# Two-layer hybrid attention trunk with convolutional feed-forward and adaptive layer norm

A Trainium2 kernel in Tile, and a series of changes to it. Each change is traced through the code, then its result is given.

The kernel runs two layers over 256 tokens of width 2048: forget-gate attention, then sliding-window attention, each followed by a convolutional feed-forward block. `stream` loads weight chunks into `wp` tiles, splits each into an `F32R` high part (scalar copy) and low part (vector subtraction) in `hl`, and queues the three-product matmuls as `go` calls that trail the loads by two. Matmuls accumulate in eight PSUM banks of `psp`, and generators held in `post` and `bg` evacuate them a step at a time. A further generator, `ada_vector`, computes the modulation columns and gates at a pace set by `ada["rate"]`. The framework derives waits from tile accesses, and slots of a tag pass on in code order.

## The inputs

The reference program's inputs, by name, type and shape:

~~~text
x: float32 [1, 256, 2048]
c: float32 [1, 2048]
positions: int32 [1, 256]
fox_w_in: float32 [1, 2048, 6160]
fox_b_f: float32 [1, 16]
fox_w_o: float32 [1, 2048, 2048]
swa_w_in: float32 [1, 2048, 2560]
swa_sinks: float32 [1, 32]
swa_w_o: float32 [1, 2048, 2048]
ada_w: float32 [2, 2048, 12288]
ada_b: float32 [2, 12288]
ffn_w_up: float32 [2, 2048, 11264]
ffn_conv_w: float32 [2, 3, 11264]
ffn_conv_b: float32 [2, 11264]
ffn_w_down: float32 [2, 5632, 2048]
ln_mix_g: float32 [2, 2048]
ln_mix_b: float32 [2, 2048]
ln_ffn_g: float32 [2, 2048]
ln_ffn_b: float32 [2, 2048]
~~~

## The kernel

This version passes the check below. Parts that the changes do not touch are left out, as marked.

~~~python
import math
from contextlib import ExitStack
import numpy as np
import concourse.bass as bass
import concourse.tile as tile
from concourse import mybir
from concourse._compat import with_exitstack
F32 = mybir.dt.float32
F32R = mybir.dt.float32r
I32 = mybir.dt.int32
AF = mybir.ActivationFunctionType
ALU = mybir.AluOpType
AX = mybir.AxisListType
P = 128
D = 2048
S = 256
NT = S // P
KC = D // P
DEPTH = 2
FH = 16
FW = 2048
SQ = 32
SKV = 4
SG = SQ // SKV
DH2 = 64
DFF = 5632
CW = 3
ALPHA = (2.0 * DEPTH) ** 0.25
EPS = 1e-5
ROPE_DIM = 16
ROPE_THETA = 500000.0
NEG = -1.0e30
WB = 512
UK = 4
@with_exitstack
def hybrid_trunk(ctx: ExitStack, tc: tile.TileContext, a: dict, out: bass.AP):
# ... lines 37 to 40 left out
    cst = ctx.enter_context(tc.tile_pool(name="cst", bufs=1))
    wp = ctx.enter_context(tc.tile_pool(name="wp", bufs=10))
    hl = ctx.enter_context(tc.tile_pool(name="hl", bufs=4))
    gp = ctx.enter_context(tc.tile_pool(name="gp", bufs=30))
    tp = ctx.enter_context(tc.tile_pool(name="tp", bufs=4))
    sp = ctx.enter_context(tc.tile_pool(name="sp", bufs=4))
    psp = ctx.enter_context(tc.tile_pool(name="psp", bufs=8, space=bass.MemoryType.PSUM))
    def wtile(name="w"):
        return wp.tile([P, 2, WB], F32, tag="w", name=name)
    def gtile(name="g"):
        return gp.tile([P, 2, S], F32R, tag="g", name=name)
    def ttile(name="t"):
        return tp.tile([P, 2 * S], F32, tag="t", name=name)
    def bank(name="sm"):
        return psp.tile([P, 512], F32, tag="ps", name=name)
    def w_banks():
        return [bank("ws").rearrange("p (a s) -> p a s", a=2) for _ in range(2)]
    def x_banks():
        return [bank("xs") for _ in range(NT)]
    def mm(o, lhsT, rhs, start=False, stop=False, **kw):
        return nc.tensor.matmul(o, lhsT, rhs, start=start, stop=stop, **kw)
    def pin(ins, on=True):
        if on:
            tc.keep_in_program_order(ins)
    def split(h, l, src):
        nc.scalar.copy(h, src)
        nc.vector.tensor_tensor(l, src, f32(h), op=ALU.subtract)
    def split_v(h, l, src):
        nc.vector.tensor_copy(h, src)
        nc.vector.tensor_tensor(l, src, f32(h), op=ALU.subtract)
    rows0 = ttile("rows0").rearrange("p (a b) -> p a b", b=P)
    NADA = 6 * KC
# ... lines 73 to 75 left out
    ones = cst.tile([P, P], F32, name="ones")
    nc.gpsimd.memset(ones, 1.0)
    ident = cst.tile([P, P], F32, name="ident")
    nc.gpsimd.memset(ident, 0.0)
    nc.gpsimd.affine_select(out=ident, in_=ident, compare_op=ALU.not_equal, fill=1.0, base=0,
                            pattern=[[-1, P]], channel_multiplier=1)
    mask = cst.tile([P, 3, P], F32, name="mask")
# ... lines 83 to 87 left out
    sel = cst.tile([P, 2, FH], F32, name="sel")
    nc.gpsimd.memset(sel, 0.0)
    for j, bases in enumerate(((64, 96), (0, 32))):
        for b in bases:
            nc.gpsimd.affine_select(out=sel[:, j, :], in_=sel[:, j, :], compare_op=ALU.not_equal,
                                    fill=1.0, base=-b, pattern=[[-1, FH]], channel_multiplier=1)
    x = cst.tile([P, NT, D], F32, name="x")
    csil = tp.tile([KC, P], F32, tag="t", name="csil")
    nc.scalar.activation(csil, rows0[:KC, 0, :], AF.Silu)
    cact = cst.tile([P, KC], F32, name="cact")
    pt = bank()
    nc.tensor.transpose(pt[:, :KC], csil, ident[:KC, :KC])
    nc.vector.tensor_copy(cact, pt[:, :KC])
    cactp = cst.tile([P, KC], F32, name="cactp")
    nc.gpsimd.tensor_scalar_mul(cactp, cact, float(P))
    acol = cst.tile([P, DEPTH, NADA], F32, name="acol")
    pt = bank()
    nc.tensor.transpose(pt[:, :NADA], rows0[:NADA, 1, :], ident[:NADA, :NADA])
    nc.vector.tensor_copy(acol[:, 0, :], pt[:, :NADA])
    NF = 2 * DFF // P
    HR = ROPE_DIM // 2
    lcol = cst.tile([P, 4, DEPTH, KC], F32, name="lcol")
    ccol = cst.tile([P, DEPTH, CW + 1, NF], F32, name="ccol")
    sink = cst.tile([P, SQ], F32, name="sink")
    nsink = cst.tile([P, SQ], F32, name="nsink")
    sint = cst.tile([P, NT, HR], F32, name="sint")
    cost = cst.tile([P, NT, HR], F32, name="cost")
    def columns():
        r = ttile("rows").rearrange("p (a b) -> p a b", b=P)
        for l in range(1, DEPTH):
            nc.gpsimd.dma_start(r[:NADA, l, :], adab[l])
        for q, nm in enumerate(("ln_mix_g", "ln_mix_b", "ln_ffn_g", "ln_ffn_b")):
            nc.gpsimd.dma_start(r[q * 32:(q + 1) * 32, 0, :], a[nm].rearrange("l (r p) -> (l r) p", p=P))
        yield
        for l in range(1, DEPTH):
            pt = bank()
            nc.tensor.transpose(pt[:, :NADA], r[:NADA, l, :], ident[:NADA, :NADA])
            yield
            nc.vector.tensor_copy(acol[:, l, :], pt[:, :NADA])
        pt = bank()
        nc.tensor.transpose(pt[:, :P], r[:, 0, :], ident)
        yield
        nc.vector.tensor_copy(lcol.rearrange("p a b c -> p (a b c)"), pt[:, :P])
        for l in range(DEPTH):
            r = ttile("rows").rearrange("p (a b) -> p a b", b=P)
            for j in range(CW):
                nc.gpsimd.dma_start(r[:NF, j, :], a["ffn_conv_w"][l, j].rearrange("(r p) -> r p", p=P))
            nc.gpsimd.dma_start(r[:NF, CW, :], a["ffn_conv_b"][l].rearrange("(r p) -> r p", p=P))
            for _ in range(4):
                yield
            pt = bank()
            for j in range(CW + 1):
                nc.tensor.transpose(pt[:, j * NF:(j + 1) * NF], r[:NF, j, :], ident[:NF, :NF])
            yield
            nc.vector.tensor_copy(ccol[:, l].rearrange("p a b -> p (a b)"), pt[:, :(CW + 1) * NF])
    def rotary():
        nc.gpsimd.dma_start(sink, a["swa_sinks"][0].partition_broadcast(P))
        posr = tp.tile([NT, P], I32, tag="t", name="posr")
        nc.gpsimd.dma_start(posr, a["positions"].rearrange("b (t p) -> (b t) p", p=P))
        yield
        nc.vector.tensor_scalar_mul(nsink, sink, -1.0)
        posf = tp.tile([NT, P], F32, tag="t", name="posf")
        nc.vector.tensor_copy(posf, posr)
        yield
        pt = bank()
        nc.tensor.transpose(pt[:, :NT], posf, ident[:NT, :NT])
        yield
        posc = cst.tile([P, NT], F32, name="posc")
        nc.vector.tensor_copy(posc, pt[:, :NT])
        inv = [float(np.float32(ROPE_THETA ** (-2.0 * i / ROPE_DIM))) for i in range(HR)]
        ang = cst.tile([P, NT, HR], F32, name="ang")
        for i in range(HR):
            nc.vector.tensor_scalar_mul(ang[:, :, i], posc, inv[i])
        nturn = cst.tile([P, NT, HR], F32, name="nturn")
        nint = cst.tile([P, NT, HR], I32, name="nint")
        nc.vector.tensor_scalar_mul(nturn, ang, 1.0 / (2.0 * math.pi))
        nc.vector.tensor_copy(nint, nturn)
        nc.vector.tensor_copy(nturn, nint)
        c1 = 6.28125
        c2 = float(np.float32(np.floor((2 * math.pi - c1) * 2 ** 21) / 2 ** 21))
        c3 = 2 * math.pi - c1 - c2
        for cc in (c1, c2, c3):
            nc.vector.scalar_tensor_tensor(ang, nturn, -cc, ang, op0=ALU.mult, op1=ALU.add)
        PI = float(np.nextafter(np.float32(math.pi), np.float32(0)))
        nc.vector.tensor_scalar(ang, ang, PI, -PI, op0=ALU.min, op1=ALU.max)
        nc.vector.scalar_tensor_tensor(nturn, ang, -1.0, ang, op0=ALU.mult, op1=ALU.max)
        nc.vector.tensor_scalar(nturn, nturn, -1.0, 0.5 * math.pi, op0=ALU.mult, op1=ALU.add)
        yield
        nc.scalar.activation(sint, ang, AF.Sin)
        nc.scalar.activation(cost, nturn, AF.Sin)
    feeds, post, work = [], [], []
    def then(fn, alone=False):
        if alone:
            lone.add(fn)
        work.append(fn)
        if len(work) == 1 and not ahead[0]:
            settle()
    ahead = [0]
    def settle(left=0):
        while work and (ahead[0] > left or not left):
            f = work.pop(0)
            rest(f, *work)
            f()
    def rest(*items):
        n = 0
        for f in items:
            if f in lone:
                n = max(n, 2)
            if f in residuals:
                residuals[f]()
                n += 1
            elif f in weights:
                n += 1
            if n > 2 - (items[0] not in weights):
                return
    residuals, weights, lone, behind = {}, set(), set(), [0]
    def defer(gen):
        post.append(gen)
    def run_post():
        for g in list(post):
            if next(g, post) is post:
                post.remove(g)
    def flush():
        while post:
            run_post()
    def stream(wsrc, row0, col, ks, use):
        for kc in ks[::2]:
            r0 = (row0 + kc) * P
            w = wtile()
            pin(nc.sync.dma_start(w, wsrc[r0:r0 + 2 * P, col:col + WB].rearrange("(k p) f -> p k f", p=P)), False)
            h = hl.tile([P, 2, WB], F32R, tag="wh", name="wh")
            l = hl.tile([P, 2, WB], F32R, tag="wl", name="wl")
            pin(nc.scalar.copy(h, w), False)
            def go(kc=kc, h=h, l=l):
                ahead[0] -= 1
                run_post()
                use(kc, h, l)
                if feeds:
                    feeds.pop(0)()
                tick()
            def residual_(w=w, h=h, l=l, go=go):
                pin(nc.vector.tensor_tensor(l, w, f32(h), op=ALU.subtract), behind[0] > 0)
                behind[0] -= 1
                del residuals[go]
            ahead[0] += 1
            weights.add(go)
            residuals[go] = residual_
            work.append(go)
            settle(2)
    def x_mm(ps, kc, h, l, stat, last, first=0, ts=range(NT)):
        for t in ts:
            for i in range(2):
                xh, xl = stat(kc + i, t)
                mm(ps[t], xh, h[:, i, :], start=kc + i == first)
                mm(ps[t], xh, l[:, i, :])
                mm(ps[t], xl, h[:, i, :], stop=kc + i == last)
    def x_mm_end(ps, stat, nk, n):
        kept = []
        def use(kc, h, l):
            end = kc >= nk - 2 * n
            x_mm(ps, kc, h, l, stat, nk - 1, ts=(0,) if end else range(NT))
            if end:
                kept.append((kc, h, l))
            if kc + 2 >= nk:
                for e in kept:
                    x_mm(ps, *e, stat, nk - 1, ts=(1,))
        return use
    def w_mm(ps, kc, h, l, last=KC - 1, first=0):
        for i in range(2):
            for f in range(4):
                o = ps[f // 2][:, f % 2, :]
                wh, wl = h[:, i, f * P:(f + 1) * P], l[:, i, f * P:(f + 1) * P]
                mm(o, wh, hH[:, kc + i, :], start=kc + i == first and f % 2 == 0, skip_group_check=True)
                mm(o, wh, hL[:, kc + i, :], skip_group_check=True)
                mm(o, wl, hH[:, kc + i, :], stop=kc + i == last, skip_group_check=True)
    def x_stationary(wsrc, col, k0, nk, stat, end=0):
        ps = x_banks()
        use = x_mm_end(ps, stat, nk, end) if end else lambda kc, h, l: x_mm(ps, kc, h, l, stat, nk - 1)
        stream(wsrc, k0, col, list(range(nk)), use)
        return ps
    def w_stationary(wsrc, col):
        ps = w_banks()
        stream(wsrc, 0, col, list(range(KC)), lambda kc, h, l: w_mm(ps, kc, h, l))
        return ps
    bg = {"wait": [], "run": [], "n": 0, "at": 0, "gap": 1}
    def later(gens, lag=1):
        bg["wait"].extend((g, lag) for g in gens)
    def step():
        bg["n"] += 1
        for e in list(bg["run"]):
            e[1] += 1
            if e[1] % e[2] == 0 and next(e[0], bg) is bg:
                bg["run"].remove(e)
        if bg["wait"] and bg["n"] >= bg["at"]:
            g, lag = bg["wait"].pop(0)
            bg["at"] = bg["n"] + bg["gap"]
            if next(g, bg) is not bg:
                bg["run"].append([g, 0, lag])
    def drain():
        while bg["wait"] or bg["run"]:
            step()
    def tick():
        ada_tick()
        if not feeds:
            step()
    cols = {}
    gates = {}
    ada_list = [(0, 3), (0, 2), (0, 4), (0, 5), (1, 0), (1, 1), (1, 3), (1, 2), (1, 4), (1, 5)]
    ada = {"gen": None, "debt": 0.0, "rate": 0.0, "gate_free": True}
    held = []
    HELD = {}
    def ada_vector(l, v):
        row = v % 3 == 2
        if (l, v) in HELD and HELD[l, v]:
            q = [cst.tile([P, 512], F32, tag=f"ha{i}", name="ha") for i in range(4)]
            part = lambda c, n: q[c // 512][:, c % 512:c % 512 + n]
            step_ = 512
        else:
            acc = cst.tile([P, D], F32, tag="acc", name="acc")
            part = lambda c, n: acc[:, c:c + n]
            step_ = D // 2
        if row:
            nc.gpsimd.dma_start(acc, a["ada_b"][l, v * D:(v + 1) * D].partition_broadcast(P))
            yield
            yield
        for k in range(KC):
            for c in range(0, D, D // 2):
                w = wtile("wa").rearrange("p a f -> p (a f)")
                pin(nc.sync.dma_start(w, a["ada_w"][l, k * P:(k + 1) * P, v * D + c:v * D + c + D // 2]), False)
                for o in range(0, D // 2, step_):
                    ac, wo = part(c + o, step_), w[:, o:o + step_]
                    if k == 0 and not row:
                        pin(nc.vector.tensor_scalar_mul(ac, wo, cact[:, 0:1]), True)
                    else:
                        pin(nc.vector.scalar_tensor_tensor(ac, wo, (cactp if row else cact)[:, k:k + 1], ac,
                                                           op0=ALU.mult, op1=ALU.add), True)
                yield
        if row:
            while not ada["gate_free"]:
                yield
            ada["gate_free"] = False
            g = cst.tile([P, D], F32, tag="gate", name="gate")
            for j in range(D // 512):
                ps = bank()
                mm(ps, ones, acc[:, j * 512:(j + 1) * 512], start=True, stop=True)
                yield
                nc.scalar.activation(g[:, j * 512:(j + 1) * 512], ps, AF.Copy, bias=1.0, scale=1.0 / P)
            gates[l, v] = g
            return
        ps = []
        def sums():
            ps.append(bank())
            for k in range(KC):
                pin(mm(ps[0][:, k:k + 1], part(k * P, P), ones[:, 0:1], start=True, stop=True))
        def finish():
            cv = cst.tile([P, KC], F32, tag=f"cv{v}", name="cv")
            pin(nc.vector.scalar_tensor_tensor(cv, ps[0][:, :KC], 1.0 if v % 3 else 0.0,
                                               acol[:, l, v * KC:(v + 1) * KC], op0=ALU.add, op1=ALU.add), True)
            cols[l, v] = cv
        if (l, v) in HELD:
            held.append((sums, finish))
            ada["held"] = not HELD[l, v]
            ready_cols.add((l, v))
        else:
            tot = sp.tile([P, KC], F32, tag="tot", bufs=1, name="tot")
            for k in range(0, KC, 4):
                tb = bank()
                for j in range(4):
                    nc.tensor.transpose(tb[:, j * P:(j + 1) * P], part((k + j) * P, P), ident)
                yield
                for j in range(4):
                    o = tb[:, j * P:(j + 1) * P]
                    nc.scalar.activation(o, o, AF.Identity, accum_out=tot[:, k + j:k + j + 1])
            yield
            ps.append(tot)
            finish()
            ada["held"] = v == 4
    ready_cols = set()
    def release():
        for s_, _ in held:
            s_()
        for _, f_ in held:
            f_()
        held.clear()
        ada["held"] = False
    def ada_step():
        if ada["gen"] is None:
            if not ada_list or ada.get("held"):
                return
            ada["gen"] = ada_vector(*ada_list.pop(0))
        if next(ada["gen"], ada) is ada:
            ada["gen"] = None
    def ada_tick():
        ada["debt"] += ada["rate"]
        while ada["debt"] >= 1.0:
            ada["debt"] -= 1.0
            ada_step()
    def ada_need(l, v):
        while (l, v) not in cols and (l, v) not in gates and (l, v) not in ready_cols:
            ada_step()
    hpad = cst.tile([P, 2 * KC * S + 64], F32R, name="hH")
    hH = hL = None
    def place(o):
        nonlocal hH, hL
        hH, hL = (hpad[:, o + a * KC * S:o + (a + 1) * KC * S].rearrange("p (k s) -> p k s", s=S) for a in range(2))
    place(20)
    def mod_turn(k, n=1):
        ps = [bank() for _ in range(n)]
        os = []
        for j in range(2):
            o = ps[j % n][:, j // n * S:(j // n + 1) * S]
            for t in range(NT):
                nc.tensor.transpose(o[:, t * P:(t + 1) * P], x[:, t, (k + j) * P:(k + j + 1) * P], ident)
            os.append(o)
        return os
    def mod_pair(G, B, k, ps, fast=False, keep=False):
        tmp = ttile()
        if fast:
# ... lines 406 to 415 left out
        split(hH[:, k:k + 2, :], hL[:, k:k + 2, :], tmp.rearrange("p (j s) -> p j s", j=2))
    def hstat(kc, t):
        return hH[:, kc, t * P:(t + 1) * P], hL[:, kc, t * P:(t + 1) * P]
    def spin(o, n):
        for _ in range(n):
            pin(mm(o[:, :3 * P], ident, mask.rearrange("p a b -> p (a b)"), start=True, stop=True))
    def modulate(G, B, norm, o=None):
        def feed(k):
            if k % 4 == 0:
                norm(k // 4)
            mod_pair(G, B, k, mod_turn(k, 2), k < 4)
        feeds.extend([lambda k=k: feed(k) for k in range(0, KC, 2)])
        for _ in range(2):
            feeds.pop(0)()
        spin(o, 2)
    def opening(plan, proj, prep):
        widths = [1, 1, 2, 2, 2]
        for v in range(2):
            cols[0, v] = cst.tile([P, KC], F32, tag=f"cv{v}", name="cv")
        onpe = [range(1, KC, 4), ()] + [(KC - 1,)] * 3
        def products(w, c0, CB, kc, ps, first):
            nb = CB // P
            for c in range(2 * nb):
                mm(ps[:, c:c + 1], w[:, c // nb, c % nb * P:(c % nb + 1) * P], cact[:, kc:kc + 1],
                   start=c == 0 and first, stop=kc == KC - 1, skip_group_check=True)
        def totals(CB, acc, ps, first, last):
            nb = CB // P
            for c in range(2 * nb):
                mm(ps[:, c:c + 1], acc[:, c // nb, c % nb * P:(c % nb + 1) * P], ones[:, 0:1],
                   start=c == 0 and first, stop=last, skip_group_check=True)
        def sums(s_, c0, CB, acc, ps):
            QK = 512 // CB
            pe = onpe[s_]
            for kq in range(0, KC, QK):
                w = wp.tile([P, QK, 2, CB], F32, tag="w", name="wo")
# ... lines 451 to 469 left out
        accs = cst.tile([P, D], F32, tag="acc", name="oacc").rearrange("p (c v f) -> p c v f", c=2, v=2)
        pair = 0
        todos = [[(*it, part) for it in items for part in range(3)] for items in plan]
        for s_, todo in enumerate(todos):
# ... lines 474 to 479 left out
            CB = widths[s_] * 2 * P
# ... lines 481 to 507 left out
    stats = cst.tile([P, NT, D // 512, nc.vector.BN_STATS_DIM], F32, name="stats")
    mhalf = cst.tile([P, 1], F32, name="mhalf")
    nc.gpsimd.memset(mhalf, -0.5)
    moments = [None] * NT
    def residual(ps, d, gate, last):
        for t in range(NT):
# ... lines 514 to 517 left out
            if last:
# ... lines 519 to 522 left out
                if d == D // 512 - 1:
                    mv = sp.tile([P, 2], F32, tag="mv", name="mv")
                    nc.vector.bn_aggr(mv, stats[:, t].rearrange("p a b -> p (a b)"))
                    rs = sp.tile([P, 2], F32, tag="rs", name="rs")
# ... lines 527 to 530 left out
    def normalise(d):
        for t in range(NT):
            mu, rs, nm = moments[t]
            xs = x[:, t, d * 512:(d + 1) * 512]
            if t == 0:
                nc.scalar.activation(xs, xs, AF.Identity, scale=rs, bias=nm)
            else:
                nc.vector.tensor_scalar(xs, xs, mu, rs, op0=ALU.subtract, op1=ALU.mult)
    def ln_rows(name, l):
        gb, bb = [], []
        for c in range(0, D, D // 2):
            for b, nm in ((gb, "_g"), (bb, "_b")):
                w = wtile("ln")
                nc.sync.dma_start(w.rearrange("p a f -> p (a f)"), a[name + nm][l, c:c + D // 2].partition_broadcast(P))
                b += [w[:, 0, :], w[:, 1, :]]
        return gb, bb
    def affine(name, l, delay):
        for _ in range(delay):
            yield
        gb, bb = ln_rows(name, l)
        yield
        for d in range(D // 512):
            c = slice(d * 512, (d + 1) * 512)
            for t in range(NT):
                pin(nc.vector.scalar_tensor_tensor(x[:, t, c], x[:, t, c], ALPHA, gb[d], op0=ALU.mult, op1=ALU.mult))
                pin(nc.vector.scalar_tensor_tensor(x[:, t, c], bb[d], ALPHA, x[:, t, c], op0=ALU.mult, op1=ALU.add))
                yield
    def scaled():
        for d in range(D // 512):
            pin(nc.scalar.mul(x[:, :, d * 512:(d + 1) * 512], x[:, :, d * 512:(d + 1) * 512], ALPHA))
            yield
    def merged(l, v, lng, lnb, ll):
        sh, sc = cols[l, v], cols[l, v + 1]
        G = sp.tile([P, KC], F32, tag="G", name="G")
        B = sp.tile([P, KC], F32, tag="B", name="B")
        nc.vector.tensor_tensor(G, sc, lcol[:, lng, ll, :], op=ALU.mult)
        nc.vector.tensor_tensor(B, sc, lcol[:, lnb, ll, :], op=ALU.mult)
        nc.vector.tensor_tensor(B, B, sh, op=ALU.add)
        return G, B
    REGS = ((0, P), (P, 3 * P))
    def exps(S_ps, nm, ss, nskc=None):
        pr = f32(gtile("pr")).rearrange("p a b -> p (a b)")[:, :3 * P]
        for r, (b, e) in enumerate(REGS):
            mk = mask[:, 2:3, :] if r == 0 else (mask[:, 0::2, :] if nskc is None else mask[:, 1:3, :])
            nc.vector.tensor_tensor_reduce(pr[:, b:e].rearrange("p (a k) -> p a k", k=P),
                                           S_ps[:, b:e].rearrange("p (a k) -> p a k", k=P), mk, -1.0,
                                           -NEG if nskc is None else nskc, ALU.add, ALU.min, nm[:, r:r + 1])
        for r, (b, e) in enumerate(REGS):
            nc.scalar.activation(pr[:, b:e], pr[:, b:e], AF.Exp, bias=nm[:, r:r + 1], scale=-1.0,
                                 accum_out=ss[:, r:r + 1])
        return pr
    def probs(S_ps):
        nm, ss = (sp.tile([P, 2, 2], F32, tag=n, name=n)[:, 0, :] for n in ("nm", "ss"))
        pr = exps(S_ps, nm, ss)
        nc.vector.reciprocal(ss, ss)
        for r, (b, e) in enumerate(REGS):
            nc.scalar.mul(pr[:, b:e], pr[:, b:e], ss[:, r:r + 1])
        return pr
    def attend(scores, outputs):
        sps = bank("S")
        scores(sps)
        yield
        pr = probs(sps)
        yield
        pT = turned(pr)
        yield
        outputs(pT)
    def turned(pr):
        tps = bank("T")
        for b in range(3):
            nc.tensor.transpose(tps[:, b * P:(b + 1) * P], pr[:, b * P:(b + 1) * P], ident)
        pT = f32(gtile("pT")).rearrange("p a b -> p (a b)")[:, :3 * P]
        nc.scalar.copy(pT, tps[:, :3 * P])
        return pT
    AV = ((0, 0, 2 * P), (P, 2 * P, 3 * P))
    def o_tile(kc):
        if kc >= KC - 4:
            return hH[:, kc, :], hL[:, kc, :]
        g = gtile("oT")
        return g[:, 0, :], g[:, 1, :]
    def out_proj(oT, full, w_o, l):
        def stat(kc, t):
            while kc not in full:
                step()
            return oT[kc][0][:, t * P:(t + 1) * P], oT[kc][1][:, t * P:(t + 1) * P]
        ps = {d: x_banks() for d in range(2)}
        def part(d, ks):
            use = x_mm_end(ps[d], stat, KC, 2) if d == D // WB - 1 else                 lambda kc, h, l_: x_mm(ps[d], kc, h, l_, stat, KC - 1)
            stream(w_o, 0, d * WB, ks, use)
        for i, ks in enumerate((range(0, 8), range(8, 12))):
            then(lambda i=i: ada.update(rate=(1.3, 0.65)[l]))
            for d in range(2):
                part(d, list(ks))
        then(lambda: (ada_need(l, 2), ada.update(rate=(1.3, 0.75)[l])))
        for d in range(D // WB):
            if d < 2:
                part(d, list(range(12, KC)))
            else:
                ps[d] = x_banks()
                part(d, list(range(KC)))
            then(lambda d=d: defer(residual(ps[d], d, gates[l, 2], True)), d == D // WB - 1)
        then(lambda: (flush(), ada.update(gate_free=True)), True)
    def fox(l, j):
        w_in, w_o = a["fox_w_in"][j], a["fox_w_o"][j]
        scale = float(P) ** -0.5
        A0, Bm = cst.tile([P, S], F32, name="A0"), gtile("Bm")[:, 0, :]
        bfc = cst.tile([P, 1], F32, name="bfc")
        nc.gpsimd.memset(bfc, 0.0)
        fh, fl = ([gtile(n).rearrange("p a b -> p (a b)").rearrange("p (k f) -> p k f", f=P) for _ in range(4)]
                  for n in ("fh", "fl"))
        for q in range(4):
            for f in (fh[q], fl[q]):
                pin(nc.scalar.mul(f, ones.rearrange("p (o f) -> p o f", o=1).broadcast_to([P, 4, P]), 0.0))
        def prep():
            for b in range(4):
                nc.sync.dma_start(bfc[32 * b:32 * b + FH, :], a["fox_b_f"][j:j + 1].rearrange("l h -> h l"))
            wf = wp.tile([P, KC, FH], F32, tag="w", name="wf")
            nc.sync.dma_start(wf, w_in[:, 3 * FW:3 * FW + FH].rearrange("(k p) f -> p k f", p=P))
            for q in range(4):
                src = wf[:, q * 4:(q + 1) * 4, :].rearrange("p k (o f) -> p k o f", o=1).broadcast_to([P, 4, 4, FH])
                th, tl = (i[q].rearrange("p k (b f) -> p k b f", b=4)[:, :, :, :FH] for i in (fh, fl))
                split(th, tl, src)
        def forget():
            lg = bank("lg")
            for kc in range(KC):
                wh, wl = fh[kc // 4][:, kc % 4, :], fl[kc // 4][:, kc % 4, :]
                mm(lg[:, :S], wh, hH[:, kc, :], start=kc == 0)
                mm(lg[:, :S], wh, hL[:, kc, :])
                mm(lg[:, :S], wl, hH[:, kc, :], stop=kc == KC - 1)
            yield
            ze, cc = ttile("ze"), ttile("cc")
            z, e, cum = ze[:, :S], ze[:, S:], cc[:, :S]
            nc.vector.tensor_scalar_add(z, lg[:, :S], bfc)
            nc.vector.scalar_tensor_tensor(e, z, -1.0, z, op0=ALU.mult, op1=ALU.max)
            nc.scalar.activation(e, e, AF.Exp, scale=-1.0)
            nc.scalar.activation(e, e, AF.Ln, bias=1.0)
            yield
            nc.vector.scalar_tensor_tensor(z, z, 0.0, e, op0=ALU.min, op1=ALU.subtract)
            nc.gpsimd.memset(e, 1.0)
            nc.vector.tensor_tensor_scan(cum, e, z, 0.0, op0=ALU.mult, op1=ALU.add)
            cH = gtile("cH")[:, 0, :]
            nc.vector.tensor_copy(cH, cum)
            nc.vector.tensor_tensor(z, cum, f32(cH), op=ALU.subtract)
            nc.gpsimd.memset(A0, 0.0)
            nc.gpsimd.memset(f32(Bm), 1.0)
            nc.vector.tensor_copy(A0[64:64 + FH, :], f32(cH)[64:64 + FH, :])
            nc.vector.tensor_copy(A0[96:96 + FH, :], z[96:96 + FH, :])
            nc.vector.tensor_scalar_mul(Bm[0:FH, :], f32(cH)[0:FH, :], -1.0)
            nc.vector.tensor_scalar_mul(Bm[32:32 + FH, :], z[32:32 + FH, :], -1.0)
            ready.append(True)
        ready = []
        oT, full = {}, set()
        olds = {}
        def evac_v(ps, V, then, old):
            for t in range(NT):
                v = f32(gtile("v")).rearrange("p a b -> p (a b)")
                if old:
                    nc.vector.tensor_tensor(v, ps[t], old[t], op=ALU.add)
                else:
                    nc.scalar.copy(v, ps[t])
                V.append(v)
                yield
            if old and old is next(iter(olds.values()))[2]:
                ada["gate_free"] = True
            later(then, 2)
        def evac_qk(ps, part, qk, old):
            for b in range(2):
                src = ps[b]
                if old:
                    src = ttile("sum").rearrange("p (a s) -> p a s", a=2)
                    nc.vector.tensor_tensor(src, ps[b], old[b].rearrange("p (a s) -> p a s", a=2), op=ALU.add)
                th, tl = gtile("qh"), gtile("ql")
                if part == 0:
                    nc.scalar.mul(th, src, scale)
                    nc.vector.scalar_tensor_tensor(tl, src, scale, f32(th), op0=ALU.mult, op1=ALU.subtract)
                else:
                    split(th, tl, src)
                qk.append((th, tl))
                yield
        def head(blk, hh, q, k, V):
            h = blk * 4 + hh
            assert ready
            qh, ql = (i[:, hh % 2, :] for i in q[hh // 2])
            kh, kl = (i[:, hh % 2, :] for i in k[hh // 2])
            A = gtile("A")[:, 0, :]
            if True:
                nc.scalar.activation(A, A0, AF.Identity, scale=sel[:, 0, h:h + 1], bias=sel[:, 1, h:h + 1])
            else:
                nc.vector.tensor_scalar(A, A0, sel[:, 0, h:h + 1], sel[:, 1, h:h + 1],
                                        op0=ALU.mult, op1=ALU.add)
            yield
            def scores(sps):
                for r in range(2):
                    o = sps[:, r * P:(r + 1) * P + r * P]
                    qs = slice(r * P, (r + 1) * P)
                    ks = slice(0, (r + 1) * P)
                    mm(o, A[:, qs], Bm[:, ks], start=True, skip_group_check=True)
                    mm(o, qh[:, qs], kh[:, ks], skip_group_check=True)
                    mm(o, qh[:, qs], kl[:, ks], skip_group_check=True)
                    mm(o, ql[:, qs], kh[:, ks], stop=True, skip_group_check=True)
            def outputs(pT):
                ops = bank("o")
                for b, (d0, s0, s1) in enumerate(AV):
                    mm(ops[:, d0:S], V[b][:, hs], pT[:, s0:s1], start=b == 0, stop=b == 1, skip_group_check=True)
                oT[h] = o_tile(h)
                full.add(h)
                split(*oT[h], ops[:, :S])
            hs = slice(hh * P, (hh + 1) * P)
            yield from attend(scores, outputs)
        TC = KC // 2
        plan = [[], [(2, 0), (1, 0)], [(1, 1), (3, 0), (3, 1)], [(3, 2), (3, 3), (0, 0), (0, 1)],
                [(0, 2), (0, 3), (0, 4), (0, 5)], [(0, 6), (0, 7)]]
        done, banks, old = {}, {}, olds
        last = {}
        for items in plan:
            for blk, k2 in items:
                last[blk] = 2 * k2 + 1
        final = plan[-1][-1][0]
        def keep(blk, part):
            ps = banks[blk][part]
            if not old and part == 0:
                gt = cst.tile([P, D], F32, tag="gate", name="gpart")
                room.extend(gt[:, i * 512:(i + 1) * 512] for i in range(D // 512))
                ada["gate_free"] = False
            g = [room.pop(0) if room else f32(gtile("part")).rearrange("p a b -> p (a b)") for _ in range(2)]
            old.setdefault(blk, []).append(g)
            for gi, pi in zip(g, ps):
                pin(nc.scalar.copy(gi, pi if part == 2 else pi.rearrange("p a s -> p (a s)")))
        room = []
        def first_block(blk, k2, part):
            ps = banks.setdefault(blk, [None] * 3)
            k = 2 * k2
            if not done.get((blk, part)):
                then(lambda: ps.__setitem__(part, (w_banks, w_banks, x_banks)[part]()))
            def use(kc, h, l):
                if part < 2:
                    w_mm(ps[part], kc, h, l, last[blk])
                else:
                    x_mm(ps[part], kc, h, l, hstat, last[blk])
            stream(w_in, 0, part * FW + blk * WB, [k, k + 1], use)
            done[blk, part] = k + 2
            if blk != final and k + 1 == last[blk]:
                then(lambda: keep(blk, part))
        opening(plan, first_block, prep)
        settle()
        later([forget(), columns(), rotary(), scaled()])
        for blk, rate in zip((0, 2, 1, 3), (1.6, 1.6, 1.5, 1.4)):
            then(lambda rate=rate: ada.update(rate=rate))
            q, k, V = [], [], []
            n = done.get((blk, 0), 0)
            def more(part, banks_, mul):
                if n == KC:
                    return banks[blk][part]
                ps = banks_()
                stream(w_in, 0, part * FW + blk * WB, list(range(n, KC)), lambda kc, h, l: mul(ps, kc, h, l, n))
                return ps
            o = old.get(blk, [None] * 3)
            wm = lambda ps, kc, h, l, n: w_mm(ps, kc, h, l, first=n)
            pq = more(0, w_banks, wm)
            then(lambda ps=pq, q=q, o=o: defer(evac_qk(ps, 0, q, o[0])))
            pk = more(1, w_banks, wm)
            then(lambda ps=pk, k=k, o=o: defer(evac_qk(ps, 1, k, o[1])))
            pv = more(2, x_banks, lambda ps, kc, h, l, n: x_mm(ps, kc, h, l, hstat, KC - 1, first=n))
            then(lambda ps=pv, V=V, o=o, hs=[head(blk, hh, q, k, V) for hh in range(4)]: defer(evac_v(ps, V, hs, o[2])))
        out_proj(oT, full, w_o, l)
    def rope(t, buf, nh):
        t1, t2, t3 = (tp.tile([P, SG, HR], F32, tag=n, bufs=1, name=n)[:, :nh, :] for n in ("r1", "r2", "r3"))
        a1, a2 = buf[:, :, 0:HR], buf[:, :, HR:2 * HR]
        cs = cost[:, t:t + 1, :].broadcast_to([P, nh, HR])
        sn = sint[:, t:t + 1, :].broadcast_to([P, nh, HR])
        nc.vector.tensor_tensor(t1, a1, sn, op=ALU.mult)
        nc.vector.tensor_tensor(t2, a2, sn, op=ALU.mult)
        nc.vector.tensor_tensor(t3, a1, cs, op=ALU.mult)
        nc.vector.tensor_tensor(a2, a2, cs, op=ALU.mult)
        nc.vector.tensor_tensor(a1, t3, t2, op=ALU.subtract)
        nc.vector.tensor_tensor(a2, a2, t1, op=ALU.add)
    def swa(l, j):
        w_in, w_o = a["swa_w_in"][j], a["swa_w_o"][j]
        KOFF = SQ * DH2
        kT = [[gtile("kT") for _ in range(SKV // 2)] for _ in range(2)]
        Vg = wtile("V")
        V = [Vg[:, t, :SKV * DH2] for t in range(NT)]
        oT, full = {}, set()
        def evac_kv(t, ps):
            kv = ttile("kv")
            nc.scalar.copy(kv, ps)
            kk = kv[:, 0:SKV * DH2].rearrange("p (h d) -> p h d", d=DH2)
            rope(t, kk, SKV)
# ... lines 819 to 852 left out
        def pair(g, n, q):
# ... lines 854 to 865 left out
            nm, ss, es = (sp.tile([P, 2, 2], F32, tag=n_, name=n_) for n_ in ("nm", "ss", "es"))
# ... lines 867 to 905 left out
    def conv_ffn(l):
        w_up, w_dn = a["ffn_w_up"][l], a["ffn_w_down"][l]
        NB = DFF // WB
        cw = lambda j, f: ccol[:, l, j, f:f + 1]
        def conv(pf, f):
            u = tp.tile([P, S], F32, tag="u", bufs=3, name="u")
            nc.scalar.activation(u, pf, AF.Identity, bias=cw(CW, f), scale=cw(2, f))
            nc.vector.scalar_tensor_tensor(u[:, 1:], pf[:, :S - 1], cw(1, f), u[:, 1:],
                                           op0=ALU.mult, op1=ALU.add)
            nc.vector.scalar_tensor_tensor(u[:, 2:], pf[:, :S - 2], cw(0, f), u[:, 2:],
                                           op0=ALU.mult, op1=ALU.add)
            return u
        def evac(ps, f0, then):
            u = None
            for f in range(5):
                v = conv(ps[f // 2][:, f % 2, :], f0 + f) if f < 4 else None
                if u is not None:
                    then(f - 1, u)
                u = v
                yield
                yield
        def silu(sil):
            def f_(f, u):
                nc.scalar.activation(sil[f // 2][:, (f % 2) * S:(f % 2 + 1) * S], u, AF.Silu)
            return f_
        def gated(sil, gT):
            def f_(f, u):
                nc.vector.tensor_tensor(u, u, sil[f // 2][:, (f % 2) * S:(f % 2 + 1) * S], op=ALU.mult)
                g = gtile("gT")
                split(g[:, 0, :], g[:, 1, :], u)
                gT.append(g)
            return f_
        sbs = [(0, 6), (6, NB)]
        for si, (b0, b1) in enumerate(sbs):
            gT = []
            then(lambda: ada.update(rate=(0.64, 0.4)[l]))
            for b in range(b0, b1):
                ps = w_stationary(w_up, b * WB)
                sil = [ttile("sil") for _ in range(2)]
                then(lambda ps=ps, b=b, sil=sil: defer(evac(ps, b * 4, silu(sil))))
                ps = w_stationary(w_up, DFF + b * WB)
                then(lambda ps=ps, b=b, sil=sil, gT=gT: defer(evac(ps, DFF // P + b * 4, gated(sil, gT))))
            def stat(kc, t, gT=gT):
                while kc >= len(gT):
                    run_post()
                return gT[kc][:, 0, t * P:(t + 1) * P], gT[kc][:, 1, t * P:(t + 1) * P]
            def ready(si=si):
                if si == 0:
                    drain()
                ada_need(l, 5)
                ada["rate"] = (0.95, 0.4)[l]
            then(ready)
            for d in range(D // WB):
                ps = x_stationary(w_dn, d * WB, b0 * 4, (b1 - b0) * 4, stat, (2, 4)[l] if si > 0 and d == D // WB - 1 else 0)
                then(lambda ps=ps, d=d, si=si: defer(residual(ps, d, gates[l, 5], si == len(sbs) - 1)),
                     si > 0 and d == D // WB - 1)
        then(lambda: (flush(), ada.update(gate_free=True)), True)
    def between(l, v, g, b, name, ll):
        ada_need(l, v)
        ada_need(l, v + 1)
        place(20 if v else 56)
        o = bank("spin")
        release()
        spin(o, 3)
        modulate(*merged(l, v, g, b, ll), normalise, o)
        behind[0] = 2
        later([affine(name, ll, 0 if v else 7)])
    for l in range(DEPTH):
        if l > 0:
            then(lambda l=l: (between(l, 0, 2, 3, "ln_ffn", l - 1), ada.update(rate=.2)), True)
            swa(l, l // 2)
        else:
            fox(l, l // 2)
        then(lambda l=l: between(l, 3, 0, 1, "ln_mix", l), True)
        conv_ffn(l)
    settle()
    gb, bb = ln_rows("ln_ffn", DEPTH - 1)
    ov = out[0].rearrange("(t p) d -> p t d", p=P)
    for t in range(NT):
        mu, rs, _ = moments[t]
        for d in range(D // 512):
            c = slice(d * 512, (d + 1) * 512)
            nc.vector.scalar_tensor_tensor(x[:, t, c], x[:, t, c], mu, gb[d], op0=ALU.subtract, op1=ALU.mult)
            nc.vector.scalar_tensor_tensor(x[:, t, c], x[:, t, c], rs, bb[d], op0=ALU.mult, op1=ALU.add)
            nc.sync.dma_start(ov[:, t, c], x[:, t, c])
_INS = ["x", "c", "positions", "fox_w_in", "fox_b_f", "fox_w_o", "swa_w_in", "swa_sinks", "swa_w_o",
        "ada_w", "ada_b", "ffn_w_up", "ffn_conv_w", "ffn_conv_b", "ffn_w_down",
        "ln_mix_g", "ln_mix_b", "ln_ffn_g", "ln_ffn_b"]
def kernel(**inputs):
# ... lines 995 to 1001 left out
    for name in _INS:
        v = _np.ascontiguousarray(inputs[name])
        arrays[f"in_{name}_dram"] = v
        args[name] = nc.dram_tensor(f"in_{name}_dram", v.shape, _mybir.dt.from_np(v.dtype),
                                    kind="ExternalInput").ap()
    out = nc.dram_tensor("out_0_dram", (1, S, D), F32, kind="ExternalOutput").ap()
# ... lines 1008 to 1012 left out
~~~

## The check

Each version is built for the chip and then run in the instruction-level simulator with its race detector on. The run must end, and the outputs must be finite and agree with the reference within bounds. A version can fail by a data race (a PSUM bank conflict among them), a semaphore race, a deadlock, NaN or inf, wrong values, a read of memory that it has not written, or a refusal by the build. The simulator fills memory that was never written with NaN and refuses most reads of bytes that still belong to an earlier tile. Tile gives a tile its slot at its first write; tiles of one tag take their slots in the order in which the code first writes them, while other ready work may be reordered; a deadlock over slots is found when the kernel is built.

## Change 1, to the kernel above

This one passes the check and is taken as given; a later change starts from it.

~~~diff
--- before.py
+++ after.py
@@ -210,13 +210,12 @@
     def flush():
         while post:
             run_post()
-    def stream(wsrc, row0, col, ks, use):
+    def stream(wsrc, row0, col, ks, use, spare={}):
         for kc in ks[::2]:
             r0 = (row0 + kc) * P
             w = wtile()
             pin(nc.sync.dma_start(w, wsrc[r0:r0 + 2 * P, col:col + WB].rearrange("(k p) f -> p k f", p=P)), False)
-            h = hl.tile([P, 2, WB], F32R, tag="wh", name="wh")
-            l = hl.tile([P, 2, WB], F32R, tag="wl", name="wl")
+            h, l = spare.get(kc) or (hl.tile([P, 2, WB], F32R, tag=n, name=n) for n in ("wh", "wl"))
             pin(nc.scalar.copy(h, w), False)
             def go(kc=kc, h=h, l=l):
                 ahead[0] -= 1
~~~

## Change 2, on top of change 1

~~~diff
--- before.py
+++ after.py
@@ -104,6 +104,8 @@
     pt = bank()
     nc.tensor.transpose(pt[:, :NADA], rows0[:NADA, 1, :], ident[:NADA, :NADA])
     nc.vector.tensor_copy(acol[:, 0, :], pt[:, :NADA])
+    onesr = cst.tile([P, P], F32R, name="onesr")
+    nc.vector.tensor_copy(onesr, ones)
     NF = 2 * DFF // P
     HR = ROPE_DIM // 2
     lcol = cst.tile([P, 4, DEPTH, KC], F32, name="lcol")
@@ -259,10 +261,13 @@
                 mm(o, wh, hH[:, kc + i, :], start=kc + i == first and f % 2 == 0, skip_group_check=True)
                 mm(o, wh, hL[:, kc + i, :], skip_group_check=True)
                 mm(o, wl, hH[:, kc + i, :], stop=kc + i == last, skip_group_check=True)
+    def spares(nk):
+        t = [hpad[:, 56 + i * 2 * WB:56 + (i + 1) * 2 * WB].rearrange("p (a f) -> p a f", a=2) for i in range(8)]
+        return {nk - 16 + 2 * i: (t[2 * i], t[2 * i + 1]) for i in range(4)}
     def x_stationary(wsrc, col, k0, nk, stat, end=0):
         ps = x_banks()
         use = x_mm_end(ps, stat, nk, end) if end else lambda kc, h, l: x_mm(ps, kc, h, l, stat, nk - 1)
-        stream(wsrc, k0, col, list(range(nk)), use)
+        stream(wsrc, k0, col, list(range(nk)), use, spares(nk) if end == 8 else {})
         return ps
     def w_stationary(wsrc, col):
         ps = w_banks()
@@ -327,8 +332,12 @@
             ada["gate_free"] = False
             g = cst.tile([P, D], F32, tag="gate", name="gate")
             for j in range(D // 512):
+                ah, al = (gtile(n).rearrange("p a b -> p (a b)") for n in ("ah", "al"))
+                split(ah, al, acc[:, j * 512:(j + 1) * 512])
+                yield
                 ps = bank()
-                mm(ps, ones, acc[:, j * 512:(j + 1) * 512], start=True, stop=True)
+                mm(ps, onesr, ah, start=True)
+                mm(ps, onesr, al, stop=True)
                 yield
                 nc.scalar.activation(g[:, j * 512:(j + 1) * 512], ps, AF.Copy, bias=1.0, scale=1.0 / P)
             gates[l, v] = g
@@ -617,10 +626,10 @@
             use = x_mm_end(ps[d], stat, KC, 2) if d == D // WB - 1 else                 lambda kc, h, l_: x_mm(ps[d], kc, h, l_, stat, KC - 1)
             stream(w_o, 0, d * WB, ks, use)
         for i, ks in enumerate((range(0, 8), range(8, 12))):
-            then(lambda i=i: ada.update(rate=(1.3, 0.65)[l]))
+            then(lambda i=i: ada.update(rate=(1.5, 0.65)[l]))
             for d in range(2):
                 part(d, list(ks))
-        then(lambda: (ada_need(l, 2), ada.update(rate=(1.3, 0.75)[l])))
+        then(lambda: (ada_need(l, 2), ada.update(rate=(1.5, 0.75)[l])))
         for d in range(D // WB):
             if d < 2:
                 part(d, list(range(12, KC)))
@@ -689,7 +698,7 @@
                     nc.scalar.copy(v, ps[t])
                 V.append(v)
                 yield
-            if old and old is next(iter(olds.values()))[2]:
+            if old and old is olds[1][2]:
                 ada["gate_free"] = True
             later(then, 2)
         def evac_qk(ps, part, qk, old):
@@ -737,43 +746,55 @@
             hs = slice(hh * P, (hh + 1) * P)
             yield from attend(scores, outputs)
         TC = KC // 2
-        plan = [[], [(2, 0), (1, 0)], [(1, 1), (3, 0), (3, 1)], [(3, 2), (3, 3), (0, 0), (0, 1)],
-                [(0, 2), (0, 3), (0, 4), (0, 5)], [(0, 6), (0, 7)]]
+        plan = [[], [(3, 0), (1, 0)], [(1, 1), (2, 0), (2, 1)], [(2, 2), (2, 3), (3, 1), (3, 2), (3, 3)],
+                [(3, 4), (3, 5), (0, 0), (0, 1), (0, 2), (0, 3)], [(0, 4), (0, 5), (0, 6), (0, 7)]]
         done, banks, old = {}, {}, olds
-        last = {}
+        visits = []
         for items in plan:
             for blk, k2 in items:
-                last[blk] = 2 * k2 + 1
-        final = plan[-1][-1][0]
-        def keep(blk, part):
-            ps = banks[blk][part]
-            if not old and part == 0:
+                if not visits or visits[-1][0] != blk:
+                    visits.append((blk, []))
+                visits[-1][1].append(k2)
+        visit = {(blk, k2): (n, 2 * ks[0], 2 * ks[-1] + 1) for n, (blk, ks) in enumerate(visits) for k2 in ks}
+        first_read = 1
+        def keep(blk, part, ps):
+            if blk == first_read and part == 0:
                 gt = cst.tile([P, D], F32, tag="gate", name="gpart")
                 room.extend(gt[:, i * 512:(i + 1) * 512] for i in range(D // 512))
                 ada["gate_free"] = False
+            parts = old.setdefault(blk, [])
+            flat = [pi if part == 2 else pi.rearrange("p a s -> p (a s)") for pi in ps]
+            if part < len(parts):
+                for gi, pi in zip(parts[part], flat):
+                    nc.vector.tensor_tensor(gi, pi, gi, op=ALU.add)
+                return
             g = [room.pop(0) if room else f32(gtile("part")).rearrange("p a b -> p (a b)") for _ in range(2)]
-            old.setdefault(blk, []).append(g)
-            for gi, pi in zip(g, ps):
-                pin(nc.scalar.copy(gi, pi if part == 2 else pi.rearrange("p a s -> p (a s)")))
+            parts.append(g)
+            for gi, pi in zip(g, flat):
+                pin(nc.scalar.copy(gi, pi))
         room = []
         def first_block(blk, k2, part):
-            ps = banks.setdefault(blk, [None] * 3)
+            n, v0, v1 = visit[blk, k2]
+            ps = banks.setdefault(n, [None] * 3)
             k = 2 * k2
-            if not done.get((blk, part)):
+            if k == v0:
                 then(lambda: ps.__setitem__(part, (w_banks, w_banks, x_banks)[part]()))
             def use(kc, h, l):
                 if part < 2:
-                    w_mm(ps[part], kc, h, l, last[blk])
+                    w_mm(ps[part], kc, h, l, v1, v0)
                 else:
-                    x_mm(ps[part], kc, h, l, hstat, last[blk])
+                    x_mm(ps[part], kc, h, l, hstat, v1, v0)
             stream(w_in, 0, part * FW + blk * WB, [k, k + 1], use)
             done[blk, part] = k + 2
-            if blk != final and k + 1 == last[blk]:
-                then(lambda: keep(blk, part))
+            if k + 1 == v1:
+                if v1 < KC - 1:
+                    then(lambda: keep(blk, part, ps[part]))
+                else:
+                    banks[blk, part] = ps
         opening(plan, first_block, prep)
         settle()
         later([forget(), columns(), rotary(), scaled()])
-        for blk, rate in zip((0, 2, 1, 3), (1.6, 1.6, 1.5, 1.4)):
+        for blk, rate in zip((0, 1, 2, 3), (1.6, 1.6, 1.6, 1.5)):
             then(lambda rate=rate: ada.update(rate=rate))
             q, k, V = [], [], []
             n = done.get((blk, 0), 0)
~~~

The change reorders the opening plan so a block may be visited twice, splits the gate sums into `F32R` halves, adds `spares`, and raises a rate. Two things are to be checked: whether `banks[blk][part]` in `more` names the PSUM banks that block 0's visit filled, and whether the `part`, `ah` and `al` tiles always find a slot among the 30 of `gp`.

Runs of one block in `plan` give visits 0 to 4: blocks 3, 1, 2, 3, 0. `banks.setdefault(n, [None] * 3)` keys by visit, and block 0's banks are stored under `banks[blk, part]`. `more` still executes `return banks[blk][part]`: for block 0 that is visit 0, block 3's first banks. Block 0's `evac_qk` and `evac_v`, traced behind `opening`, thus become their last readers.

`psp` has eight slots. Block 3's three parts hold six and block 1's part 0 two. That pair is freed by `keep` after (1, 1), which needs `hH` chunks 2 and 3, whose column sums `totals` writes into a ninth bank. The six wait for `qh` and `v` tiles, written in tag order behind the `part` tiles of block 1's part 2, which copy banks still without slots. The circle is closed.

The printed `gp` tiles before the loop number 8 + 1 + 14 = 23 of 30. A second fault, block 2's pending `go` for `kc` 12 reading `n` already rebound to 12, would restart its V sum, but the build stops first.

Verdict: it deadlocks.

Result: the version deadlocked.

~~~text
DeadlockException: Deadlock detected!
Tile cps_236 (needed by I-411, InstMatmult from kernel.py::61) is waiting for a slot of tag 'ps' of pool 'psp' (bufs=8); all of that tag's slots are held by ws_214, ws_215, ws_298, ws_299, ws_374, ws_375, xs_340, xs_341.
Tile wh_491 (needed by I-493, InstTensorCopy from kernel.py::221) is waiting for a slot of tag 'wh' (without tag= or offset=, a tile's tag is its name) of pool 'hl' (bufs=4); all of that tag's slots are held by wh_333, wh_367, wh_417, wh_449.
Tile wo_816 (needed by I-817, InstDMACopy from kernel.py::460) is waiting for a slot of tag 'w' of pool 'wp' (bufs=10); all of that tag's slots are held by w_489, w_525, w_564, w_594, w_636, w_674, w_715, w_745, w_775, wo_697.
If the tiles on a line above must be live at the same time, raise bufs= for their tag or give some of them another tag.
[cut]
~~~

## Change 3, to the kernel above

~~~diff
--- before.py
+++ after.py
@@ -618,10 +618,10 @@
             use = x_mm_end(ps[d], stat, KC, 2) if d == D // WB - 1 else                 lambda kc, h, l_: x_mm(ps[d], kc, h, l_, stat, KC - 1)
             stream(w_o, 0, d * WB, ks, use)
         for i, ks in enumerate((range(0, 8), range(8, 12))):
-            then(lambda i=i: ada.update(rate=(1.3, 0.65)[l]))
+            then(lambda i=i: ada.update(rate=(1.4, 0.65)[l]))
             for d in range(2):
                 part(d, list(ks))
-        then(lambda: (ada_need(l, 2), ada.update(rate=(1.3, 0.75)[l])))
+        then(lambda: (ada_need(l, 2), ada.update(rate=(1.4, 0.75)[l])))
         for d in range(D // WB):
             if d < 2:
                 part(d, list(range(12, KC)))
~~~

The change raises the `ada` rate that `out_proj` sets for layer 0 from 1.3 to 1.4 in both places. Two things are to be checked: whether the `ps` banks that `ada_vector` now takes at earlier ticks find slots among the eight beside those of `out_proj` and `attend`, and whether the `wa` tiles interleave with the `w` tiles of `stream` in `wp` without a circular wait.

Before `out_proj`, the last 4 ticks of `opening` at 1.6 and blocks 2, 1 and 3 with 21, 18 and 12 ticks at 1.6, 1.5 and 1.4 make 83.8 steps. Vectors (0, 3) and (0, 2) take 38 and 39, so `out_proj` starts with 6 steps of (0, 4) made and 0.8 owed. Its remaining 32 steps fit into 32 ticks at 1.4, and `ada["held"] = v == 4` then stops the list. Steps 33 to 36, at ticks 19 to 21, write one `tb` each, whose reads are traced before the next `bank()`. `stat` has forced all 16 heads into `full` by tick 14, so `attend` holds nothing. Accumulation d = 2 uses two banks there and `tb` one, and d = 3 adds two only at tick 25, when no `tb` is unread; at least four remain for d = 0 and d = 1, given after ticks 14 and 16 to `residual`, which `run_post` advances at every `go`.

Each `wa` tile gets its DMA and its pinned reads in one step, before the `yield`. `settle(2)` leaves at most three `w` tiles with a read still untraced, so 3 + 1 of ten slots are bound. Every other holder's reads stand earlier in the code, so no circle closes.

Verdict: it passes the check.

Result: the version passed the check.

## Change 4, to the kernel above

~~~diff
--- before.py
+++ after.py
@@ -618,10 +618,10 @@
             use = x_mm_end(ps[d], stat, KC, 2) if d == D // WB - 1 else                 lambda kc, h, l_: x_mm(ps[d], kc, h, l_, stat, KC - 1)
             stream(w_o, 0, d * WB, ks, use)
         for i, ks in enumerate((range(0, 8), range(8, 12))):
-            then(lambda i=i: ada.update(rate=(1.3, 0.65)[l]))
+            then(lambda i=i: ada.update(rate=(1.5, 0.65)[l]))
             for d in range(2):
                 part(d, list(ks))
-        then(lambda: (ada_need(l, 2), ada.update(rate=(1.3, 0.75)[l])))
+        then(lambda: (ada_need(l, 2), ada.update(rate=(1.5, 0.75)[l])))
         for d in range(D // WB):
             if d < 2:
                 part(d, list(range(12, KC)))
~~~

The change raises the `ada` rate that `out_proj` sets for layer 0 from 1.3 to 1.5 in both places. Two things are to be checked: whether the `wa` tiles and their pinned vector instructions, now traced earlier, leave the ten `wp` slots free of a circular wait, and whether the banks `ada_vector` takes for `tb` and the gate sums get slots beside the open accumulations of `out_proj`.

In `ada_vector` a `wa` tile's DMA and the pinned `scalar_tensor_tensor` reads stand in one step, ahead of the `yield`. At any rate, therefore, no step ends with a `wa` whose reader is untraced. `settle(2)` leaves two `go` calls pending, so at most three `w` tiles await an untraced read, and a new `wa` makes four of ten. The reads of the remaining holders are traced already, so a slot frees without any later line and `wp` forms no circle.

The ticks before `out_proj` give 4 × 1.6 in `opening` and 21 × 1.6 + 18 × 1.5 + 12 × 1.4, together 83.8 steps; (0, 3) and (0, 2) need 38 + 39 = 77. The gate sums are thus finished, and only (0, 4) runs here: its remaining 32 steps within 32 × 1.5 = 48, after which `held` stops the list. Its four `tb` writes fall at ticks 18 to 20, one unread at a time. There d = 2 holds two banks, leaving five for `residual`'s four of d = 0 and d = 1. At tick 25, d = 3 adds two: 2 + 2, with four left for banks passed nine or more ticks before to `residual`, which `run_post` advances at every `go`.

Verdict: it passes the check.

Result: the version passed the check.
